# A change to a kernel

A Trainium2 kernel in Tile. Each change is traced through the code before it is run; then its result is given, and at the end why.

## The inputs

From the reference program:

~~~python
D_MODEL = 1024
BATCH = 1
SEQ = 1024
DEPTH = 2
GRID_W = 64
CTX_LEN = 256
N_EVEN = (DEPTH + 1) // 2
N_ODD = DEPTH // 2
EPS = 1e-6
CONV_W = 4
LRU_WIDTH = D_MODEL // 2
LRU_BLOCKS = 8
LRU_BLOCK = LRU_WIDTH // LRU_BLOCKS
LRU_C = 8.0
RET_HEADS = 4
RET_DK = D_MODEL // 16
RET_DV = D_MODEL // 8
RET_CHUNK = 128
ROPE_BASE = 10000.0
HG_HEADS = 4
HG_DK = D_MODEL // 8
HG_DV = D_MODEL // 8
GDN_HEADS = 4
GDN_DK = D_MODEL // 8
GDN_DV = D_MODEL // 8
LIN_CHUNK = 64
D_FF = 4 * D_MODEL
EV_SIZES = (LRU_WIDTH, LRU_WIDTH, RET_HEADS * RET_DK, RET_HEADS * RET_DK, RET_HEADS * RET_DV, RET_HEADS * RET_DV)
OD_SIZES = (HG_HEADS * HG_DK, HG_HEADS * HG_DK, HG_HEADS * HG_DK, HG_HEADS * HG_DV, HG_HEADS * HG_DV,
            GDN_HEADS * GDN_DK, GDN_HEADS * GDN_DK, GDN_HEADS * GDN_DV, GDN_HEADS * GDN_DV, 2 * GDN_HEADS, 2 * GDN_HEADS)
EV_IN = sum(EV_SIZES)
OD_IN = sum(OD_SIZES)
MIX_WIDTH = LRU_WIDTH + RET_HEADS * RET_DV
F32 = jnp.float32
~~~

The reference program's inputs, by name, type and shape:

~~~text
x: float32 [1, 1024, 1024]
c: float32 [1, 1024]
ctx: float32 [1, 256, 1024]
c_ctx: float32 [1024]
ada_w: float32 [2, 1024, 6144]
ada_b: float32 [2, 6144]
norm1_g: float32 [2, 1024]
norm2_g: float32 [2, 1024]
mix_w_out: float32 [2, 1024, 1024]
mlp_w1: float32 [2, 1024, 4096]
mlp_w2: float32 [2, 4096, 1024]
ev_w_in: float32 [1, 1024, 2560]
lru_conv_w: float32 [1, 4, 512]
lru_conv_b: float32 [1, 512]
lru_wa: float32 [1, 2, 8, 64, 64]
lru_ba: float32 [1, 2, 512]
lru_wx: float32 [1, 2, 8, 64, 64]
lru_bx: float32 [1, 2, 512]
lru_lambda: float32 [1, 2, 512]
ret_log_gamma: float32 [1, 2, 4]
od_w_in: float32 [1, 1024, 4624]
hg_lb_logits: float32 [2, 1, 512]
gdn_conv_w: float32 [1, 4, 1536]
gdn_a_log: float32 [1, 2, 4]
gdn_dt_bias: float32 [1, 2, 4]
final_g: float32 [1024]
~~~

## The kernel

This version passes the check below. Parts that the changes do not touch are left out, as marked.

~~~python
from contextlib import ExitStack
from itertools import chain
import numpy as np
import concourse.bass as bass
import concourse.tile as tile
from concourse import mybir
from concourse._compat import with_exitstack
F32 = mybir.dt.float32
F32R = mybir.dt.float32r
U8 = mybir.dt.uint8
BF16 = mybir.dt.bfloat16
AF = mybir.ActivationFunctionType
ALU = mybir.AluOpType
MUL, ADD, SUB, MAX = ALU.mult, ALU.add, ALU.subtract, ALU.max
D = 1024
NC_ = 256
NL = 1024
T = NC_ + NL
KT = D // 128
EPS = 1e-6
PADW = T + 6
LATP = NC_ + 3
ALL_CH = ((NC_, 512), (NC_ + 512, 512), (0, NC_))
OUT_CH = ((0, NC_), (NC_, 512), (NC_ + 512, 512))
LAT_CH = ((NC_, 512), (NC_ + 512, 512))
NQ = 16
PRE = 8
class Ctx:
    pass
# ... lines 30 to 36 stand in the diff
    K.wr = ctx.enter_context(tpool(K, "wr", 2))
    K.wp = ctx.enter_context(tpool(K, "wp", 2))
    K.pmm = ctx.enter_context(tc.tile_pool(name="pmm", bufs=4, space=PS))
    K.psm = ctx.enter_context(tc.tile_pool(name="psm", bufs=4, space=PS))
    K.dram = ctx.enter_context(tc.tile_pool(name="dram", bufs=1, space=bass.MemoryType.DRAM))
    cm = K.const.tile([128, 6, 128], F32, name="cm")
    nc.sync.dma_start(out=cm, in_=A["cm"])
    K.ident, K.ones, K.GT, K.LE, K.LT, K.GE = (cm[:, i, :] for i in range(6))
    K.mhalf = K.const.tile([128, 8], F32, name="mhalf")
    nc.vector.memset(K.mhalf, -0.5)
    K.adab = K.const.tile([128, 2, 48], F32, name="adab")
    nc.sync.dma_start(out=K.adab, in_=A["adab"])
    K.gn = K.const.tile([128, 5, KT], F32, name="gn")
    nc.sync.dma_start(out=K.gn, in_=A["gn"])
    K.mod = [K.const.tile([128, 48, 2], F32, name=f"mod{l}") for l in range(2)]
    K.modA = [K.const.tile([128, 2, KT, 2], F32, name=f"modA{l}") for l in range(2)]
    K.ydr = [[K.dram.tile([128, T], F32, name=f"ydr{l}{k}") for k in range(8)] for l in range(2)]
    K.xdr = K.dram.tile([128, KT, NL], F32, name="xdr")
    K.sdr = [[K.dram.tile([128, 4, 512], F32, name=f"sdr{w}{q}") for q in range(NQ)] for w in range(2)]
    K.hop = {p: [K.dram.tile([128, 512], F32, name=f"hop{p}{q}") for q in range(NQ)] for p in range(1, 8)}
    K.p1dr = [K.dram.tile([128, 512], F32, name=f"p1dr{q}") for q in range(PRE)]
    return K
def load_c(K, pool, tmp):
    nc = K.nc
    s = pool.tile([128, 2, D], F32, name="sbc")
    t = pool.tile([128, D], BF16, name="sdummy")
    for w in range(2):
        nc.sync.dma_start(out=s[:, w, :], in_=K.A["cvec"][w:w + 1, :].to_broadcast([128, D]))
        for o in (0, 512):
            th = tmp.tile([128, 512], F32, name="nt", tag="nt", bufs=2)
            nc.scalar.activation(out=th, in_=s[:, w, o:o + 512], func=AF.Sigmoid)
            nc.vector.tensor_tensor(s[:, w, o:o + 512], s[:, w, o:o + 512], th, MUL)
    return s, t
def ada_tile(K, l, ft, sd, which):
    nc = K.nc
    s, dummy = sd
    raw = K.wr.tile([128, KT, 128], F32, name="raw", tag="raw")
    nc.sync.dma_start(out=raw, in_=K.A["adaT"][l, ft].rearrange("p (k c) -> p k c", c=128))
    r = raw.rearrange("p k c -> p (k c)")
    for w in which:
        nc.vector.scalar_tensor_tensor(
            out=dummy, in0=r, scalar=1.0, in1=s[:, w, :], op0=MUL, op1=MUL,
            accum_out=K.mod[l][:, ft, w:w + 1])
def ada_steps(K, l, m, sd, which=(0, 1)):
    nc = K.nc
    for ft in range(m * 8, m * 8 + 8):
        ada_tile(K, l, ft, sd, which)
        if ft == m * 8 + 7:
            w0, w1 = which[0], which[-1] + 1
            md = K.mod[l][:, m * 8:m * 8 + 8, w0:w1]
            nc.vector.tensor_tensor(
                md, md, K.adab[:, l, m * 8:m * 8 + 8].unsqueeze(2).to_broadcast([128, 8, w1 - w0]), ADD)
            if m in (1, 4):
                g = K.gn[:, 2 * l + (m == 4), :].unsqueeze(2).to_broadcast([128, 8, w1 - w0])
                nc.vector.scalar_tensor_tensor(
                    out=K.modA[l][:, int(m == 4), :, w0:w1], in0=md, scalar=1.0, in1=g, op0=ADD, op1=MUL)
        yield
def ada_rows(K, pool, sT, f0):
    nc = K.nc
    ps = K.psm.tile([128, 512], F32, name="sm", tag="sm")
    for g in range(0, KT, 2):
        raw = pool.tile([128, 2, 512], F32, name="adr", tag="adr", bufs=5)
        nc.sync.dma_start(out=raw, in_=K.A["adaw0"][:, g:g + 2, f0 * 128:f0 * 128 + 512])
        for k in range(g, g + 2):
            nc.tensor.matmul(ps[:2, :], sT[:, k, :], raw[:, k - g, :], start=(k == 0), stop=(k == KT - 1))
    row = pool.tile([2, 512], F32, name="adro", tag="adro", bufs=2)
    nc.scalar.activation(out=row, in_=ps[:2, :], func=AF.Copy)
    return row
def ada_cols(K, row, f0):
    nc = K.nc
    pt = K.psm.tile([128, 512], F32, name="sm", tag="sm")
    for i in range(4):
        nc.tensor.transpose(pt[:, 2 * i:2 * i + 2], row[:, i * 128:(i + 1) * 128], K.ident[:2, :2])
    md = K.mod[0][:, f0:f0 + 4, :]
    nc.vector.tensor_tensor(md, pt[:, 0:8].rearrange("p (f w) -> p f w", w=2),
                            K.adab[:, 0, f0:f0 + 4].unsqueeze(2).to_broadcast([128, 4, 2]), ADD)
    if f0 >= 8:
# ... lines 114 to 136 stand in the diff
            self.q.append(wprep(self.K, self.srcs[self.i]))
            self.i += 1
    def get(self):
        w = self.q.pop(0)
        self.fill()
# ... lines 142 to 148 stand in the diff
    out = K.pmm.tile([128, 512], F32, name="mm", tag="mm")[:M, :n]
    for k in range(kn):
        h, lo = H[k][:, c0:c0 + n], L[k][:, c0:c0 + n]
        nc.tensor.matmul(out, w[:, 0, k, :], h, start=(k == 0), stop=False)
        nc.tensor.matmul(out, w[:, 0, k, :], lo, start=False, stop=False)
        nc.tensor.matmul(out, w[:, 1, k, :], h, start=False, stop=(k == kn - 1))
    return out
def rstd_steps(K, pool, xt, c0, n, ready=lambda: KT, evac=True, order=tuple(range(KT)), nb=2):
    nc = K.nc
    while not ready():
        yield
    acc = pool.tile([128, 512], F32, name="nacc", tag="nacc", bufs=nb)
    nc.scalar.activation(out=acc[:, :n], in_=xt[order[0]][:, c0:c0 + n], func=AF.Square)
    for i in range(1, KT):
        d = order[i]
        while ready() <= i:
            yield
        sq = pool.tile([128, 512], F32, name="nsq", tag="nsq", bufs=2)
        nc.scalar.activation(out=sq[:, :n], in_=xt[d][:, c0:c0 + n], func=AF.Square)
        nc.vector.tensor_tensor(acc[:, :n], acc[:, :n], sq[:, :n], ADD)
        yield
    m = n // 128
    ms = K.psm.tile([128, 512], F32, name="sm", tag="sm")
    for c in range(m):
        nc.tensor.matmul(ms[:, c:c + 1], acc[:, c * 128:(c + 1) * 128], K.ones[:, 0:1], start=True, stop=True)
    v = pool.tile([128, 4], F32, name="nv", tag="nv", bufs=2)
    nc.vector.tensor_scalar(out=v[:, :m], in0=ms[:, :m], scalar1=1.0 / D, scalar2=EPS, op0=MUL, op1=ADD)
    nc.gpsimd.tensor_tensor(v[:, :m], v[:, :m], K.mhalf[:, :m], ALU.pow)
    yield
    pb = K.psm.tile([128, 512], F32, name="sm", tag="sm")
    for c in range(m):
        nc.tensor.transpose(pb[:, c * 128:(c + 1) * 128], v[:, c:c + 1].to_broadcast([128, 128]), K.ident)
    if not evac:
        return pb
    rs = pool.tile([128, 512], F32, name="nrs", tag="nrs", bufs=nb)
    nc.scalar.activation(out=rs[:, :n], in_=pb[:, :n], func=AF.Copy)
    return rs
def rstd_cols(K, pool, xt, c0, n):
    g = rstd_steps(K, pool, xt, c0, n)
    while True:
        try:
            next(g)
        except StopIteration as e:
            return e.value
def norm_apply(K, pool, xt, c0, n, sA, sB, H, L, o0, rs, d):
    nc = K.nc
    if True:
# ... lines 196 to 199 left out
        nc.vector.scalar_tensor_tensor(
            out=L[d][:, o0:o0 + n], in0=t[:, :n], scalar=sB(d), in1=H[d][:, o0:o0 + n].bitcast(F32),
            op0=ADD, op1=SUB)
# ... lines 203 to 207 left out
        K.HL = ([K.big.tile([128, T], F32R, name="hH", tag="hH") for _ in range(KT)],
                [K.big.tile([128, T], F32R, name="hL", tag="hL") for _ in range(KT)])
    return K.HL
def seg_copy_pad(K, dst, ps, c0, n):
    o = 2 + c0 if c0 < NC_ else LATP + 2 + c0 - NC_
    K.nc.scalar.activation(out=dst[:, o:o + n], in_=ps, func=AF.Copy)
# ... lines 214 to 218 left out
def conv(K, xp, out, w, b, lo=0, hi=PADW - 3):
    nc = K.nc
    n = hi - lo
    if b is None:
        nc.vector.tensor_scalar(out=out[:, lo:hi], in0=xp[:, lo:hi], scalar1=w(0), scalar2=None, op0=MUL)
    else:
        nc.vector.tensor_scalar(out=out[:, lo:hi], in0=xp[:, lo:hi], scalar1=w(0), scalar2=b, op0=MUL, op1=ADD)
    for i in range(1, 4):
        nc.vector.scalar_tensor_tensor(
            out=out[:, lo:hi], in0=xp[:, lo + i:hi + i], scalar=w(i), in1=out[:, lo:hi], op0=MUL, op1=ADD)
def lru_params(K, pool):
    nc, A = K.nc, K.A
# ... lines 231 to 248 left out
def softplus(K, pool, out, y, shape, tag):
    nc = K.nc
    e = pool.tile(shape, F32, name="spe", tag=tag + "spe")
    s = pool.tile(shape, F32, name="sps", tag=tag + "sps")
    q = pool.tile(shape, F32, name="spq", tag=tag + "spq")
# ... lines 254 to 265 left out
def lru_tile(K, pool, P, j, xp, G):
    nc = K.nc
    NP = PADW - 3
# ... lines 269 to 274 left out
    for d in range(2):
        ri = [pool.tile([128, NP], F32, name=f"lri{g}", tag=f"lri{g}", bufs=1) for g in range(2)]
        for g in range(2):
            for c0, n in segs:
                ps = K.psm.tile([128, 512], F32, name="sm", tag="sm")
                nc.tensor.matmul(ps[:, :n], wab[:, d, g, :], u[:, c0:c0 + n], start=True, stop=True)
                nc.scalar.activation(out=ri[g][:, c0:c0 + n], in_=ps[:, :n], func=AF.Sigmoid,
                                     bias=P.gb[:, d, g, j:j + 1])
        a, v = ri
# ... lines 284 to 302 left out
        hs.append(h)
    hf, hb = hs
    for o, p0, n in ((0, 0, NC_), (NC_, LATP, NL)):
        nc.vector.tensor_tensor(hf[:, p0:p0 + n], hf[:, p0:p0 + n], hb[:, p0:p0 + n], ADD)
        nc.vector.tensor_tensor(G[:, o:o + n], hf[:, p0:p0 + n], G[:, o:o + n], MUL)
    nc.sync.dma_start(out=K.ydr[0][j], in_=G[:, :T])
def tok_major(K, src, o_of_chunk, dst, nch, evac):
    nc = K.nc
    for g in range(0, nch, 4):
        m = min(4, nch - g)
        ps = K.psm.tile([128, 512], F32, name="sm", tag="sm")
        for c in range(m):
            o = o_of_chunk(g + c)
            nc.tensor.transpose(ps[:, c * 128:(c + 1) * 128], src[:, o:o + 128], K.ident)
        evac(g, m, ps)
def ret_params(K, pool):
    nc, A = K.nc, K.A
# ... lines 320 to 360 left out
def ret_pair(K, pool, P, p, q, k, v):
# ... lines 362 to 364 left out
    for hh in range(2):
# ... lines 366 to 368 left out
        for g, m in CH_GROUPS:
# ... lines 370 to 372 left out
            src = ps[:, :m * 128].rearrange("p (c f) -> p c f", f=128)[:, :, r0:r0 + 64]
            for d in range(2):
                nc.vector.tensor_scalar(out=kd[:, g:g + m, d, :], in0=src, scalar1=P.kd[:, h, d:d + 1],
                                        scalar2=None, op0=MUL)
        vt = pool.tile([128, 10, 128], F32, name="rvt", tag="rvt", bufs=1)
        for g, m in CH_GROUPS:
# ... lines 379 to 381 left out
            nc.scalar.activation(out=vt[:, g:g + m, :], in_=ps[:, :m * 128], func=AF.Copy)
# ... lines 383 to 389 left out
        ordf = list(range(10))
        ordb = [1, 0, 9, 8, 7, 6, 5, 4, 3, 2]
        for g, m in CH_GROUPS:
# ... lines 393 to 398 left out
            nc.scalar.activation(out=snap[0:64, g + 1:g + 1 + nf, :], in_=ps3[0:64, :nf, :], func=AF.Copy)
            if g == 0:
                nc.scalar.activation(out=snap[64:128, 9, :], in_=ps3[64:128, 0, :], func=AF.Copy)
                nc.scalar.activation(out=snap[64:128, 0, :], in_=ps3[64:128, 1, :], func=AF.Copy)
            else:
                lo = 1 if g == 2 else 0
                nc.scalar.activation(out=snap[64:128, g + lo - 1:g + m - 1, :], in_=ps3[64:128, lo:m, :], func=AF.Copy)
# ... lines 406 to 409 left out
        for g, m in CH_GROUPS:
# ... lines 411 to 423 left out
            st = pool.tile([128, 4, 6], F32, name="rst", tag="rst", bufs=2)
            mv = pool.tile([128, 4, 2], F32, name="rmv", tag="rmv", bufs=2)
            for c in range(m):
                nc.vector.bn_stats(out=st[:, c, :], in_=po[:, c * 128:(c + 1) * 128])
                nc.vector.bn_aggr(out=mv[:, c, :], in_=st[:, c, :])
# ... lines 429 to 432 left out
            for c in range(m):
                nc.vector.tensor_scalar(out=on[:, c, :], in0=po[:, c * 128:(c + 1) * 128], scalar1=mv[:, c, 0:1],
                                        scalar2=rs[:, c:c + 1], op0=SUB, op1=MUL)
# ... lines 436 to 440 left out
    nc = K.nc
    nc.scalar.activation(out=dst[:, o:o + n], in_=ps, func=AF.Sigmoid)
    nc.vector.tensor_tensor(dst[:, o:o + n], dst[:, o:o + n], ps, MUL)
def copy_evac(K, dst, ps, o, n):
    K.nc.scalar.activation(out=dst[:, o:o + n], in_=ps, func=AF.Copy)
def acc_x(K, l, m, d, xt, ps, c0, n):
    wi = 1 if c0 < NC_ else 0
    with K.tc.high_priority(offset=100):
        K.nc.vector.scalar_tensor_tensor(out=xt[d][:, c0:c0 + n], in0=ps, scalar=K.mod[l][:, 8 * m + d, wi:wi + 1],
                                     in1=xt[d][:, c0:c0 + n], op0=MUL, op1=ADD)
    K.nacc += 1
    tick(K)
def gemm2(K, l, m, ws, rhs, xt, c0, n):
    nc = K.nc
    for d in range(KT):
        ps = K.pmm.tile([128, 512], F32, name="mm", tag="mm")
        o = ps[:, :n]
        last = len(ws) - 1
        for f, w in enumerate(ws):
            gH, gL = (t[:, c0:c0 + n] for t in rhs[f])
            nc.tensor.matmul(o, w[:, 0, d, :], gH, start=(f == 0), stop=False)
            nc.tensor.matmul(o, w[:, 0, d, :], gL, start=False, stop=False)
            nc.tensor.matmul(o, w[:, 1, d, :], gH, start=False, stop=(f == last))
        acc_x(K, l, m, d, xt, o, c0, n)
def to_hl(K, y, k, c0, n, o=None):
    nc = K.nc
    H, L = hl_tiles(K)
    o = c0 if o is None else o
    nc.scalar.activation(out=H[k][:, c0:c0 + n], in_=y[:, o:o + n], func=AF.Copy)
    nc.vector.tensor_tensor(L[k][:, c0:c0 + n], y[:, o:o + n], H[k][:, c0:c0 + n].bitcast(F32), SUB)
def out_proj(K, npool, l, xt, groups):
    H, L = hl_tiles(K)
    ws = WStream(K, [K.A["wout"][l, d] for d in range(KT)] * len(groups), K.wx)
    for i, chs in enumerate(groups):
        ws.side = int(i == 0)
        for d in range(KT):
            w = ws.get()
            for c0, n in chs:
                acc_x(K, l, 2, d, xt, gemm(K, w, H, L, c0, n), c0, n)
        drain(K)
        queue(K, len(chs) * 5 // 2, *(norm_steps(K, npool, l, 1, xt, c0, n) for c0, n in chs))
def mlp_up(K, pool, w, H, L, gH, gL, c0, n):
    nc = K.nc
    ps = gemm(K, w, H, L, c0, n)
    r = pool.tile([128, 512], F32, name="gr", tag="gr", bufs=2)
# ... lines 486 to 492 stand in the diff
    H, L = hl_tiles(K)
    NB = 16
    A = K.A
    def srcs(b):
        return [A["w1"][l, 2 * b], A["w1"][l, 2 * b + 1], A["w2"][l, 2 * b], A["w2"][l, 2 * b + 1]]
    seq = [(0, chunks[:n0]), (0, chunks[n0:])] + [(b, chunks) for b in range(1, NB - 2)]
    seq += [(b, chs) for chs in tail for b in (NB - 2, NB - 1)]
    ws = WStream(K, [w for b, _ in seq for w in srcs(b)], K.wx)
    hid = [(pool.tile([128, T], F32R, name=f"gH{f}"), pool.tile([128, T], F32R, name=f"gL{f}")) for f in range(2)]
    for i, (b, chs) in enumerate(seq):
        if i == 1:
            drain(K)
        ws.side = int(i > 1)
        for f in range(2):
            w = ws.get()
            for c0, n in chs:
                mlp_up(K, pool, w, H, L, hid[f][0], hid[f][1], c0, n)
                tick(K)
        w2 = [ws.get(), ws.get()]
        for c0, n in chs:
            if b == NB - 1 and c0 + n == T:
                K.nacc = 0
                queue(K, 3, urgent(K, after(c0, n, lambda: K.nacc)))
            gemm2(K, l, 5, w2, hid, xt, c0, n)
            if b == NB - 1 and c0 + n < T:
                queue(K, 2, after(c0, n, lambda: KT))
    drain(K)
class Shifted:
    def __init__(self, t, o):
        self.t, self.o = t, o
    def __getitem__(self, ix):
        p, c = ix
        return self.t[p, c.start - self.o:c.stop - self.o]
def tpool(K, name, bufs=1, side=None):
    return K.tc.tile_pool(name=name, bufs=bufs, side=side, reuse_waits="tile")
class scope:
    def __init__(self, K, name, npx, nw):
        self.K, self.name, self.npx, self.nw = K, name, npx, nw
    def __enter__(self):
        K = self.K
        self.st = ExitStack()
        K.px = self.st.enter_context(tpool(K, "px" + self.name, self.npx))
        K.wx = self.st.enter_context(tpool(K, "wx" + self.name, 1)) if self.nw > 2 else None
    def __exit__(self, *a):
        self.st.close()
def norm_steps(K, pool, l, half, xt, c0, n, ready=lambda: KT):
    H, L = hl_tiles(K)
# ... lines 540 to 545 left out
def urgent(K, g):
    while True:
        with K.tc.high_priority(offset=300):
            if next(g, g) is g:
                return
        yield
def queue(K, rate, *gens):
    K.rate, K.bg = rate, chain(K.bg, *gens)
def tick(K):
    for _ in range(K.rate):
        next(K.bg, None)
def drain(K):
    for _ in K.bg:
# ... lines 559 to 562 left out
def layer0_in(K, e0, dbg):
    nc, A = K.nc, K.A
    H, L = hl_tiles(K)
    apool = e0.enter_context(tpool(K, "ada"))
    K.sr = e0.enter_context(tpool(K, "sr", 2))
    with tpool(K, "n0") as np_:
# ... lines 569 to 574 left out
        def load(c0, n):
            for d in range(KT):
                nc.sync.dma_start(out=xt[d][:, c0:c0 + n], in_=A["xT"][:, d, c0:c0 + n])
# ... lines 578 to 588 left out
        load(*ALL_CH[0])
# ... lines 590 to 592 left out
        load(*ALL_CH[1])
# ... lines 594 to 599 left out
        ws = WStream(K, [A["evw"][f] for f in order], K.wx)
        ada_cols(K, q4, 4)
        load(*ALL_CH[2])
# ... lines 603 to 607 left out
        todo = [(0, m, (0, 1)) for m in (2, 3, 4, 5)]
        todo += [(1, m, (0, 1) if m < 2 else (0,)) for m in (1, 0, 2, 3, 4, 5)]
        K.side = chain.from_iterable(ada_steps(K, l, m, sd, wh) for l, m, wh in todo)
    if dbg == "h0":
        return H, L
    with tpool(K, "t1") as p1:
        P = lru_params(K, p1)
        for j in range(4):
            ws.side = 3 * (j > 0)
# ... lines 617 to 619 left out
            wx, wg = ws.get(), ws.get()
            for c0, n in ALL_CH:
                seg_copy_pad(K, xp, gemm(K, wx, H, L, c0, n), c0, n)
                nc.scalar.activation(out=G[:, c0:c0 + n], in_=gemm(K, wg, H, L, c0, n), func=AF.Gelu_apprx_tanh)
            lru_tile(K, p1, P, j, xp, G)
    with tpool(K, "t2") as p2:
        P = ret_params(K, p2)
        os_ = []
        for p in range(2):
            ws.side = 1
            ts = []
            for i in range(4):
                t = K.px.tile([128, PADW], F32, name="px", tag="px")
                w = ws.get()
                for c0, n in ALL_CH:
                    copy_evac(K, t, gemm(K, w, H, L, c0, n), c0, n)
                ts.append(t)
# ... lines 637 to 639 left out
        ws.side = 0
        for h in range(4):
            z = K.px.tile([128, PADW], F32, name="px", tag="px")
            w = ws.get()
# ... lines 644 to 646 left out
            ys.append(z)
# ... lines 648 to 653 left out
    K.side2 = wsum_steps(K, 1)
# ... lines 655 to 657 left out
        for c0, n in OUT_CH:
# ... lines 659 to 665 left out
    with tpool(K, "t4") as p4:
# ... lines 667 to 675 left out
        for _ in chain(K.side, K.side2):
# ... lines 677 to 679 left out
    nc, A = K.nc, K.A
# ... lines 681 to 695 left out
def gdn_gates(K, pool, tmp, P, H, L):
    nc, A = K.nc, K.A
    raw = tmp.tile([128, KT, 16], F32, name="graw")
    nc.sync.dma_start(out=raw, in_=A["odg"])
    w = tmp.tile([128, 2, KT, 16], F32R, name="gw")
    nc.scalar.activation(out=w[:, 0], in_=raw, func=AF.Copy)
    nc.vector.tensor_tensor(w[:, 1], raw, w[:, 0].bitcast(F32), SUB)
    gt = tmp.tile([16, T], F32, name="ggt")
    for c0, n in ALL_CH:
        copy_evac(K, gt, gemm(K, w, H, L, c0, n, M=16), c0, n)
# ... lines 706 to 741 left out
def conv_silu(K, pool, xp, cw, lo, hi):
    nc = K.nc
    u = pool.tile([128, PADW - 3], F32, name="cu", tag="cu", bufs=1)
    conv(K, xp, u, cw, None, lo, hi)
    for o in range(lo, hi, 512):
        e = min(hi, o + 512)
        nc.scalar.activation(out=xp[:, o:e], in_=u[:, o:e], func=AF.Sigmoid)
        nc.vector.tensor_tensor(xp[:, o:e], u[:, o:e], xp[:, o:e], MUL)
def gdn_spill(K, h, slot, g, m, src):
    K.nc.sync.dma_start(out=K.rec[h][g:g + m, :, slot, :].rearrange("c p t -> p c t"), in_=src)
def gdn_stage1(K, pool, P, h, q, k):
# ... lines 753 to 757 left out
    NP = PADW - 3
    spill = lambda slot, g, m, src: gdn_spill(K, h, slot, g, m, src)
# ... lines 760 to 762 left out
    for g, m in CH_GROUPS:
# ... lines 764 to 769 left out
        st = pool.tile([128, 4, 128], F32, name="gst", tag="gst", bufs=2)
        nc.scalar.activation(out=st[:, :m, :], in_=v3(ps, m), func=AF.Copy)
        spill(2, g, m, st[:, :m, :])
# ... lines 773 to 787 left out
    for g, m in CH_GROUPS:
        Ds = []
        for d, (lhs, msk) in enumerate(((K.GT, K.LE), (K.LT, K.GE))):
# ... lines 791 to 797 left out
            Ds.append(Dd)
        if g >= 2:
# ... lines 800 to 803 left out
            for d in range(2):
                st = pool.tile([128, 4, 128], F32, name="gst", tag="gst", bufs=2)
                nc.vector.tensor_tensor(st[:, :m], v3(ps, m), Ds[d][:, :m], MUL)
                spill(5 + 2 * d, g, m, st[:, :m])
# ... lines 808 to 825 left out
        for b in range(4):
            r = slice(32 * b, 32 * b + 32)
            nc.scalar.activation(out=Wd[r, g:g + m], in_=Wn[r, :m, r], func=AF.Copy)
# ... lines 829 to 852 left out
def gdn_values(K, pool, P, h, v, lr):
    nc = K.nc
    ri = pool.tile([128, 10], F32, name="gri", tag="gri", bufs=2)
    nc.scalar.activation(out=ri, in_=lr, func=AF.Sqrt)
# ... lines 857 to 859 left out
    for g, m in CH_GROUPS:
        ps = sm()
        st = pool.tile([128, 4, 128], F32, name="gst", tag="gst", bufs=2)
        for c in range(m):
            o = pad_chunk(g + c)
            nc.tensor.transpose(ps[:, c * 128:(c + 1) * 128], v[:, o:o + 128], K.ident)
            nc.scalar.activation(out=st[:, c], in_=ps[:, c * 128:(c + 1) * 128], func=AF.Copy, scale=ri[:, g + c:g + c + 1])
        gdn_spill(K, h, 3, g, m, st[:, :m])
def gdn_levels(K, pool, P, h):
# ... lines 869 to 874 left out
    for g, m in CH_GROUPS:
# ... lines 876 to 891 left out
        nc.scalar.activation(out=PT[:, :m], in_=v3(psT, m), func=AF.Copy)
        nc.vector.copy_predicated(PT[:, :m], B3(P.odd, m), Bt)
        nc.scalar.activation(out=Q[:, :m], in_=v3(psB, m), func=AF.Copy)
        nc.scalar.activation(out=Bt, in_=v3(psB, m), func=AF.Copy)
        nc.vector.copy_predicated(Q[:, :m], B3(P.odd, m), F)
        for lev in range(2):
            if lev == 1:
                Q, E = lv(), lv()
                nc.scalar.activation(out=E[0:64, :m], in_=F[0:64], func=AF.Copy)
                nc.scalar.activation(out=E[64:128, :m], in_=Bt[64:128], func=AF.Copy)
                nc.scalar.activation(out=Q[0:64, :m], in_=Bt[0:64], func=AF.Copy)
                nc.scalar.activation(out=Q[64:128, :m], in_=F[64:128], func=AF.Copy)
# ... lines 904 to 907 left out
                nc.scalar.activation(out=PT[:, :m], in_=v3(psT, m), func=AF.Copy)
# ... lines 909 to 923 left out
def gdn_stage2(K, pool, fpool, P, h, keep=None):
# ... lines 925 to 930 left out
    def load(h, d, i):
        c = ORD[d][i]
        t = pool.tile([128, 6, 128], F32, name="grec", tag=f"grec{d}", bufs=2)
        r = K.rec[h][c]
        if d == 0:
            nc.sync.dma_start(out=t, in_=r[:, 0:6]) if c >= 2 else (
                nc.sync.dma_start(out=t[:, 0:1], in_=r[:, 0:1]), nc.sync.dma_start(out=t[:, 2:5], in_=r[:, 2:5]))
        else:
            if c >= 2:
                nc.sync.dma_start(out=t[:, 0:4], in_=r[:, 0:4])
                nc.sync.dma_start(out=t[:, 4:6], in_=r[:, 6:8])
            else:
                nc.sync.dma_start(out=t[:, 0:1], in_=r[:, 0:1])
                nc.sync.dma_start(out=t[:, 2:4], in_=r[:, 2:4])
                nc.sync.dma_start(out=t[:, 4:5], in_=r[:, 6:7])
        return t
    recs = {(h, d): load(h, d, 0) for h, d in chains}
    for i in range(10):
        for h, d in chains:
            R = recs[h, d]
            if i < 9:
                recs[h, d] = load(h, d, i + 1)
# ... lines 953 to 966 left out
            if i < 9:
                nc.scalar.activation(out=w2, in_=ps[:, 1], func=AF.Copy, scale=P.s2[:, h, c, d:d + 1])
                nc.tensor.matmul(ps[:, 2], R[:, 2], w2, start=True, stop=True)
            if c >= 2:
# ... lines 971 to 975 left out
                if c not in seen[h]:
                    seen[h][c] = 1
                    nc.scalar.activation(out=oc, in_=ps[:, 3], func=AF.Copy, scale=P.eg[:, c, col:col + 1])
# ... lines 979 to 990 left out
            if d == 1 and i in (7, 9):
                sl, idx = (slice(1, 3), (2, 3, 4, 5)) if i == 7 else (slice(0, 4, 3), (0, 1, 6, 7))
                quad = lambda t: t.rearrange("p (a t) -> p a t", a=4)[:, sl]
                ot = yield from finish_heads(K, fpool, oacc[h].rearrange("p (a b) t -> p a b t", b=2)[:, sl],
                                  lambda c: oacc[h][:, idx[c]], 1.0 / 128,
                                  P.eq[:, h].rearrange("p (a b) -> p a b", b=2)[:, sl],
                                  None if keep is not None else quad(K.ydr[1][4 + h][:, NC_:T]), quad(K.zdr[h]),
                                  3 if keep is None else 4)
                if keep is not None:
                    keep.append((ot, sl))
            yield
def finish_heads(K, pool, o4, oc, sc, bias4, dst, zsrc=None, nb=3):
# ... lines 1003 to 1005 left out
    if zsrc is not None:
# ... lines 1007 to 1013 left out
    if bias4 is None:
# ... lines 1015 to 1018 left out
    on = pool.tile([128, 2, 2, 128], F32, name="fon", tag="s2k", bufs=nb)
# ... lines 1020 to 1024 left out
    if zsrc is None:
        ot = fot()
        nc.scalar.activation(out=ot, in_=pt, func=AF.Copy)
    else:
        nc.vector.tensor_tensor(ot, ot, pt, MUL)
    if dst is not None:
        nc.sync.dma_start(out=dst, in_=pair(ot, 256))
    return ot
def gla_params(K, pool):
    nc, A = K.nc, K.A
    P = Ctx()
    lo = pool.tile([128, 8], F32, name="hlo")
    nc.gpsimd.dma_start(out=lo, in_=A["hlb"])
    e = pool.tile([128, 8], F32, name="hle")
    nc.vector.tensor_tensor(e, lo, lo, SUB)
# ... lines 1040 to 1045 left out
    nc.vector.tensor_tensor(P.lb, e, e, SUB)
# ... lines 1047 to 1054 left out
def gla_head(K, pool, P, h, q, sf, sb, v, late):
# ... lines 1056 to 1059 left out
    for g, m in CH_GROUPS:
# ... lines 1061 to 1064 left out
        nc.scalar.activation(out=vt[:, g:g + m, :], in_=v3(ps, m), func=AF.Copy)
# ... lines 1066 to 1070 left out
    for d, src in enumerate((sf, sb)):
        nc.vector.tensor_scalar(out=src[:, :T], in0=src[:, :T], scalar1=P.om[:, 4 * d + h:4 * d + h + 1],
                                scalar2=P.lb[:, 4 * d + h:4 * d + h + 1], op0=MUL, op1=ADD)
    def group(g, m):
# ... lines 1075 to 1078 left out
        F = [src[:, t0:t0 + n] for src in (sf, sb)]
# ... lines 1080 to 1082 left out
        if lat:
            Qd = pool.tile([128, 2, 512], F32, name="hQ", tag="hQ", bufs=2)
            X.append(Qd)
# ... lines 1086 to 1095 left out
            nc.scalar.activation(out=sc, in_=v3(ps, m), func=AF.Copy)
            scs[g] = sc
        s = 1
        for lev in range(7):
            if lat:
# ... lines 1101 to 1105 left out
                nc.scalar.activation(out=km.rearrange("p (n e s) -> p n e s", e=2, s=s), in_=mix(Kd, 0, n), func=AF.Copy)
# ... lines 1107 to 1123 left out
        for c0 in range(0, m, 2):
# ... lines 1125 to 1130 left out
            nc.scalar.activation(out=kt, in_=v3(ps, 4), func=AF.Copy)
            kts.append((c0, kt))
        for c0, kt in kts:
# ... lines 1134 to 1138 left out
            nc.scalar.activation(out=incs[:, :, g + c0:g + c0 + 2, :].rearrange("p d c v -> p c d v"),
                                 in_=ps.rearrange("p (c d v) -> p c d v", c=2, d=2), func=AF.Copy)
# ... lines 1141 to 1151 left out
    for g, m in CH_GROUPS[1:]:
# ... lines 1153 to 1162 left out
        next(f)
        late.append(f)
def drive(*gens):
    gens = list(gens)
    while gens:
        for g in list(gens):
            if next(g, gens) is gens:
# ... lines 1170 to 1172 left out
def z_tile(K, pool, w, k, tag, bufs):
    H, L = hl_tiles(K)
    for c0, n in LAT_CH:
        zt = pool.tile([128, 512], F32, name="zt", tag=tag, bufs=bufs)
        silu_evac(K, zt, gemm(K, w, H, L, c0, n), 0, n)
        K.nc.sync.dma_start(out=K.zdr[k][:, c0 - NC_:c0 - NC_ + n], in_=zt)
def layer1(K, dbg, out):
    nc, tc, A = K.nc, K.tc, K.A
    H, L = hl_tiles(K)
    K.sc0.__exit__()
    K.rec = [K.dram.tile([10, 128, 8, 128], F32, name=f"rec{h}") for h in range(4)]
    K.sysd = [K.dram.tile([2, 128, 10, 32], F32, name=f"sysd{h}") for h in range(4)]
    K.sysr = [K.dram.tile([80, 32, 32], F32, name=f"sysr{h}") for h in range(4)]
    K.wdr = [K.dram.tile([128, 10, 128], F32, name=f"wdr{h}") for h in range(4)]
    K.zdr = [K.dram.tile([128, NL], F32, name=f"zdr{h}") for h in range(4)]
    with scope(K, "b", 6, 2), tpool(K, "gp") as gp:
# ... lines 1189 to 1192 left out
        with tpool(K, "wx1") as K.wx, ExitStack() as e1:
            order = [f + h for h in range(4) for f in (24, 20, 28, 32)]
            ws = WStream(K, [A["odw"][f] for f in order], K.wx)
            def pre(*which):
                ts = []
                for i in which:
# ... lines 1199 to 1204 left out
                    ts.append((t, ws.get(), i))
# ... lines 1206 to 1210 left out
            for h in range(4):
# ... lines 1212 to 1223 left out
                z_tile(K, p1, ws.get(), h, "gst", 2)
        order = [f + h for h in range(4) for f in (12, 4, 8, 0)] + [16, 17, 18, 19]
        ws = WStream(K, [A["odw"][f] for f in order], ahead=1)
        with tpool(K, "g2", side="right") as p2:
# ... lines 1228 to 1233 left out
            for h in range(4):
                v, sf, sb, q = (npx() for _ in range(4))
                w = ws.get()
# ... lines 1237 to 1239 left out
                for t in (sf, sb):
                    w = ws.get()
                    for c0, n in ALL_CH:
                        nc.scalar.activation(out=t[:, c0:c0 + n], in_=gemm(K, w, H, L, c0, n), func=AF.Sigmoid)
                w = ws.get()
# ... lines 1245 to 1253 left out
                for _ in gla:
                    ns2 += RS2
                    while ns2 >= 1:
                        ns2 -= 1
                        next(s2, None)
            flush()
            for _ in s2:
                pass
        xs = ExitStack()
        xpool = xs.enter_context(tpool(K, "xl", side="right"))
        xt = [Shifted(xpool.tile([128, NL], F32, name=f"xl{d}"), NC_) for d in range(KT)]
        p3 = es.enter_context(tpool(K, "g3"))
        keep = []
        for _ in gdn_stage2(K, p2s, p3, P, 3, keep):
            pass
        ys = []
        for k in range(4):
            z = npx()
            w = ws.get()
            for c0, n in LAT_CH:
                silu_evac(K, z, gemm(K, w, H, L, c0, n), c0, n)
            o = npx()
            nc.gpsimd.dma_start(out=o[:, NC_:T], in_=K.ydr[1][k][:, NC_:T])
            nc.vector.tensor_tensor(z[:, NC_:T], z[:, NC_:T], o[:, NC_:T], MUL)
            ys.append((k, z))
        for k in (4, 5, 6):
            o = npx()
            nc.gpsimd.dma_start(out=o[:, NC_:T], in_=K.ydr[1][k][:, NC_:T])
            ys.append((k, o))
        for c0, n in LAT_CH:
            for k, y in ys:
                to_hl(K, y, k, c0, n)
        if dbg == "y1":
            for k, y in ys:
                nc.sync.dma_start(out=K.ydr[1][k][:, NC_:T], in_=y[:, NC_:T])
        wo = lambda c: [A["wout"][1, d] for d in range(KT)]
        ws = WStream(K, wo(0) + [A["wout"][1, :, :, 7, :].rearrange("d p c -> p d c")] + wo(1))
        for c0, n in LAT_CH:
            for d in range(KT):
                nc.gpsimd.dma_start(out=xt[d][:, c0:c0 + n], in_=K.xdr[:, d, c0 - NC_:c0 - NC_ + n])
        c0, n = LAT_CH[0]
        for d in range(KT):
            acc_x(K, 1, 2, d, xt, gemm(K, ws.get(), H, L, c0, n, kn=7), c0, n)
        for ot, sl in keep:
            quad = lambda t: t[:, NC_:T].rearrange("p (a t) -> p a t", a=4)[:, sl]
            o3 = ot.rearrange("p (a t) -> p a t", a=2)
            if dbg == "y1":
                nc.sync.dma_start(out=quad(K.ydr[1][7]), in_=o3)
            nc.scalar.activation(out=quad(H[7]), in_=o3, func=AF.Copy)
            nc.vector.tensor_tensor(quad(L[7]), o3, quad(H[7]).bitcast(F32), SUB)
        es.close()
    if dbg in ("y1", "gla"):
        xs.close()
        return
    with tpool(K, "top") as tp:
# ... lines 1309 to 1318 stand in the diff
            c0, n = LAT_CH[1]
            for d in range(KT):
                acc_x(K, 1, 2, d, xt, gemm(K, ws.get(), H, L, c0, n), c0, n)
            drain(K)
            ws = WStream(K, src)
            queue(K, 2, st_norm(K, np_, 1, xt, 1, ops))
            for q in range(PRE):
                first_quad(K, pp, ws.get(), q, ops)
            drain(K)
        xs.close()
        K.wx = xs.enter_context(tpool(K, "wx7", side="right"))
        K.wl.append(K.wx)
        rx = xs.enter_context(tpool(K, "rx7", 2, side="right"))
        K.rl += [K.wr, rx, rx]
        with tpool(K, "hid") as hp:
            for q in range(NQ):
                up_quad(K, hp, ws, q, ops)
    with tpool(K, "xm") as xp_, tpool(K, "wx8", 2) as wx8, tpool(K, "n8") as np_:
        xt = [Shifted(xp_.tile([128, NL], F32, name=f"xm{d}"), NC_) for d in range(KT)]
        down(K, 1, xt, wx8, rx, lambda c0, n, ready, order: final(K, np_, xt, out, c0, n, ready, order))
# ... lines 1339 to 1345 stand in the diff
            src = K.A[("w1", "w2")[i]][l, 2 * q + f].rearrange("p (s k) c -> p s k c", s=2)[:, :, 2 * hf:2 * hf + 2]
            nc.gpsimd.dma_start(out=raw[:, 4 * f:4 * f + 4].rearrange("p (s k) c -> p s k c", s=2), in_=src)
        return raw
    raw = load(*todo[0])
    yield
    for n, (i, q, hf) in enumerate(todo):
        b = [raw[:, 2 * j:2 * j + 2] for j in range(4)]
        a11, a12, a21, a22 = b if i == 0 else (b[0], b[2], b[1], b[3])
        tt = nc.vector.tensor_tensor
        tt(a22, a21, a22, ADD)
        tt(a21, a11, a21, SUB)
        tt(a11, a22, a11, SUB)
        tt(a12, a12, a11, SUB)
        nc.gpsimd.dma_start(out=K.sdr[i][q][:, :, 256 * hf:256 * hf + 256],
                            in_=raw.rearrange("p (j k) c -> p j (k c)", j=4))
        if n + 1 < len(todo):
            raw = load(*todo[n + 1])
        yield
def up_ops(K, pool):
    H, L = hl_tiles(K)
    t0, t1 = ((c0, c0 + n) for c0, n in LAT_CH)
    cut = lambda k, t: (H[k][:, t[0]:t[1]], L[k][:, t[0]:t[1]])
    ops = {1: [cut(k, t0) for k in range(4)], 2: [cut(k + 4, t0) for k in range(4)],
           3: [cut(k + 4, t1) for k in range(4)], 5: [cut(k, t1) for k in range(4)]}
    for p in (4, 6, 7):
        ops[p] = [tuple(pool.tile([128, 512], F32R, name=f"to{p}{k}{i}") for i in range(2)) for k in range(4)]
    return ops
def split(K, x, op, b=None):
    nc = K.nc
    h, lo = op
    if b is None:
        nc.scalar.activation(out=h, in_=x, func=AF.Copy)
        nc.vector.tensor_tensor(lo, x, h.bitcast(F32), SUB)
    else:
        nc.scalar.activation(out=h, in_=x, func=AF.Identity, bias=b)
        nc.vector.scalar_tensor_tensor(out=lo, in0=x, scalar=b, in1=h.bitcast(F32), op0=ADD, op1=SUB)
def st_norm(K, pool, l, xt, ci, ops):
    nc = K.nc
    c0, n = LAT_CH[ci]
    sA, sB = norm_args(K, l, 1, 0)
    for d in range(KT):
        nc.gpsimd.dma_start(out=K.xdr[:, d, c0 - NC_:c0 - NC_ + n], in_=xt[d][:, c0:c0 + n])
    rs = yield from rstd_steps(K, pool, xt, c0, n, nb=1)
    yield
    x = lambda d, i: xt[d][:, LAT_CH[i][0]:LAT_CH[i][0] + n]
# ... lines 1391 to 1400 left out
    nc.vector.tensor_tensor(df, m[:, 4:8], m[:, 0:4], SUB)
    for j in range(4):
        x11, x12, x21, x22 = x(j, 0), x(j, 1), x(j + 4, 0), x(j + 4, 1)
        stt = lambda out, a, s, b: nc.vector.scalar_tensor_tensor(out=out, in0=a, scalar=s, in1=b, op0=ADD, op1=SUB)
        scale(j)
        nc.vector.tensor_tensor(x11, x12, x11, SUB)
# ... lines 1407 to 1421 left out
def up_prod(K, ps, w, half, op, first, last):
    nc = K.nc
    for k in range(4):
        h, lo = op[k]
        i = 4 * half + k
        nc.tensor.matmul(ps, w[:, 0, i, :], h, start=(first and k == 0), stop=False, skip_group_check=True)
        nc.tensor.matmul(ps, w[:, 0, i, :], lo, start=False, stop=False, skip_group_check=True)
        nc.tensor.matmul(ps, w[:, 1, i, :], h, start=False, stop=(last and k == 3), skip_group_check=True)
    tick(K)
def mm_tile(K):
    return K.pmm.tile([128, 512], F32, name="mm", tag="mm")
def sq_relu(K, dst, src):
    nc = K.nc
    nc.scalar.activation(out=dst, in_=src, func=AF.Relu)
    nc.scalar.activation(out=dst, in_=dst, func=AF.Square)
def first_pair(K, pool, w, q, ops, between=lambda p1: None):
# ... lines 1438 to 1440 left out
    p1 = pool.tile([128, 512], F32, name="sp1", tag="sp1", bufs=2)
    nc.scalar.activation(out=p1, in_=b1, func=AF.Copy)
    between(p1)
    up_prod(K, b1, w, 1, ops[2], False, True)
    h11 = pool.tile([128, 512], F32, name="sh11", tag="sh11", bufs=2)
# ... lines 1446 to 1450 left out
    K.nc.gpsimd.dma_start(out=K.p1dr[q], in_=p1)
def up_quad(K, pool, ws, q, ops):
    nc = K.nc
    til = lambda nm, b: pool.tile([128, 512], F32, name=nm, tag=nm, bufs=b)
    tt = nc.vector.tensor_tensor
# ... lines 1456 to 1458 left out
    def p6(p1):
        nonlocal b2, w
        w = ws.get()
        b2 = mm_tile(K)
        up_prod(K, b2, w, 0, ops[6], True, False)
        tt(u2, b2, p1, ADD)
    def p5():
        nonlocal w3, b3
        w3 = ws.get()
        b3 = mm_tile(K)
        up_prod(K, b3, w3, 0, ops[5], True, False)
    w, w3 = None, None
    if q < PRE:
        p1, h11 = til("sp1", 2), til("sh11", 2)
        nc.sync.dma_start(out=p1, in_=K.p1dr[q])
        nc.sync.dma_start(out=h11, in_=K.hop[1][q])
        p6(p1)
        p5()
        up_prod(K, b2, w, 1, ops[7], False, False)
        tt(u3, b2, p1, ADD)
        tt(h22, b3, u3, ADD)
        b4 = mm_tile(K)
        up_prod(K, b4, ws.get(), 0, ops[3], True, True)
        tt(u2, b3, u2, ADD)
        tt(h12, b4, u2, ADD)
        up_prod(K, b2, w3, 1, ops[4], False, True)
        tt(h21, b2, p1, ADD)
    else:
        p1, h11 = first_pair(K, pool, ws.get(), q, ops, p6)
        up_prod(K, b2, w, 1, ops[7], False, False)
        tt(u3, b2, p1, ADD)
        p5()
        tt(h22, b3, u3, ADD)
        up_prod(K, b2, w3, 1, ops[4], False, True)
        tt(h21, b2, p1, ADD)
        up_prod(K, b3, ws.get(), 0, ops[3], False, True)
        tt(h12, b3, u2, ADD)
    for h in (h22, h21, h12):
        sq_relu(K, h, h)
    t1, t2, t3, t4 = (til(f"st{i}", 1) for i in range(1, 5))
    tt(t1, h12, h11, SUB)
    tt(t3, h22, h12, SUB)
    tt(t2, h22, t1, SUB)
    tt(t4, h21, t2, SUB)
    for p, t in ((2, h21), (3, h22), (5, t1), (7, t3), (6, t2), (4, t4)):
        nc.gpsimd.dma_start(out=K.hop[p][q], in_=t)
def down(K, l, xt, wx, rx, after):
    nc, A = K.nc, K.A
    w2 = A["w2"]
    order = (1, 6, 2, 7, 5, 4, 3)
    def wop(p, q):
        s = lambda i: K.sdr[1][q][:, i].rearrange("p (k c) -> p k c", c=128)
        return {1: lambda: w2[l, 2 * q][:, 0:4], 2: lambda: w2[l, 2 * q + 1][:, 0:4],
                4: lambda: w2[l, 2 * q + 1][:, 4:8], 6: lambda: s(0), 7: lambda: s(1), 3: lambda: s(2),
                5: lambda: s(3)}[p]()
    src = [[(0, 4, wop(p, q)), (4, 8, K.hop[p][q].rearrange("p (k c) -> p k c", c=128))]
           for p in order for q in range(NQ)]
    ws = WStream(K, src, K.wx, wx, wx, ahead=3)
    K.rl = [K.wr, K.wr, rx, rx]
    for c0, n in LAT_CH:
        for d in range(KT):
            nc.sync.dma_start(out=xt[d][:, c0:c0 + n], in_=K.xdr[:, d, c0 - NC_:c0 - NC_ + n])
    (a0, n), (a1, _) = LAT_CH
    bank = {}
    def acc(key, d0, c0):
        for d in range(4):
            acc_x(K, l, 5, d0 + d, xt, bank[key][d], c0, n)
    for p in order:
        key = "B" if p in (6, 7, 4) else "A"
        if p in (1, 6, 5):
            bank[key] = [mm_tile(K) if key == "A" else K.psm.tile([128, 512], F32, name="sm", tag="sm")
                         for _ in range(4)]
        if p == 3:
            queue(K, 1, after(a0, n, lambda: KT, tuple(range(KT))))
        for q in range(NQ):
            w = ws.get()
            rh, rl = (w[:, i, 4:8].rearrange("p k c -> p (k c)") for i in range(2))
            for d in range(4):
                o = bank[key][d]
                nc.tensor.matmul(o, w[:, 0, d, :], rh, start=(p in (1, 6, 5) and q == 0), stop=False, skip_group_check=True)
                nc.tensor.matmul(o, w[:, 0, d, :], rl, start=False, stop=False, skip_group_check=True)
                nc.tensor.matmul(o, w[:, 1, d, :], rh, start=False, stop=(p in (2, 4, 3) and q == NQ - 1),
                                 skip_group_check=True)
            tick(K)
        if p == 1:
            for d0, c0 in ((0, a1), (4, a1), (4, a0)):
                acc("A", d0, c0)
        elif p == 6:
            acc("B", 0, a1)
        elif p == 2:
            acc("A", 0, a0)
        elif p == 7:
            acc("B", 4, a1)
        elif p == 5:
            acc("A", 4, a1)
        elif p == 4:
            acc("B", 4, a0)
        else:
            drain(K)
            K.nacc = 4
            queue(K, 3, urgent(K, after(a1, n, lambda: K.nacc, (4, 5, 6, 7, 0, 1, 2, 3))))
            acc("A", 0, a1)
            drain(K)
def final(K, pool, xt, out, c0, n, ready, order=tuple(range(KT))):
    nc = K.nc
    rs = yield from rstd_steps(K, pool, xt, c0, n, ready, False, order)
    for d in order:
# ... lines 1566 to 1570 left out
def hybrid_kernel(ctx, tc, A, out, dbg=None, D_=None):
    K = setup(ctx, tc, A)
    nc = K.nc
    K.sc0 = scope(K, "a", 8, 3)
# ... lines 1575 to 1591 left out
    if dbg == "h0":
        H, L = r
# ... lines 1594 to 1602 left out
    else:
        layer1(K, dbg, out)
        if dbg == "g1":
            for h in range(4):
                for sl in range(8):
                    lo = 2 if sl in (1, 5, 7) else 0
                    nc.sync.dma_start(out=D_["drec"][h, lo:, :, sl], in_=K.rec[h][lo:, :, sl])
# ... lines 1610 to 1615 left out
def kernel(**inputs):
# ... lines 1617 to 1620 left out
    aps = {n: nc.dram_tensor(n, a.shape, F32, kind="ExternalInput").ap() for n, a in arrays.items()}
# ... lines 1622 to 1627 left out
def host_arrays(I):
    f4 = np.float32
    I = {k: np.asarray(v) for k, v in I.items()}
    A = {}
# ... lines 1632 to 1640 left out
    def ftiles(w):
        k, f = w.shape
        return w.reshape(k // 128, 128, f // 128, 128).transpose(2, 1, 0, 3)
    A["wout"] = np.stack([ftiles(I["mix_w_out"][l]) for l in range(2)])
    A["w1"] = np.stack([ftiles(I["mlp_w1"][l]) for l in range(2)])
# ... lines 1646 to 1672 left out
    for lev in range(7):
        w = 1 << lev
        hm.append((l_ // (2 * w) == i_ // (2 * w)) & (l_ // w != i_ // w))
# ... lines 1676 to 1692 left out
~~~

## The check

Each version is built for the chip and then run in the instruction-level simulator with its race detector on. The run must end, and the outputs must be finite and agree with the reference within bounds. A version can fail by a data race, a semaphore race, a deadlock, NaN or inf, wrong values, a read of memory that it has not written, or a refusal by the build. The simulator fills memory that was never written with NaN and refuses most reads of bytes that still belong to an earlier tile. Tile gives a tile its slot at its first write; tiles of one tag take their slots in the order in which the code first writes them, while other ready work may be reordered; a deadlock over slots is found when the kernel is built. The race detector takes semaphore waits and drains, with what follows from them, as order. Queue order serves between TensorE's matmuls and transposes, except in the row-tile case below; on another engine it does not order a compute instruction's write after an earlier compute instruction's read, whatever the distance. It also counts as data races, when nothing orders them, two engines on one PSUM bank and 32-partition quadrant, reads included; two matmuls from different row tiles of one tiling mode into one bank and quadrant; and two Pool instructions in which different Q7 cores both read or both write the same 16 partitions, the cores being counted from each operand's start partition. A wait on an engine's compute instruction covers its earlier compute instructions. Most reads of SBUF or PSUM bytes last written under another tensor's name are refused, padding included.

## Change 1, to the kernel above

~~~diff
--- before.py
+++ after.py
@@ -30,7 +30,7 @@
 def setup(ctx, tc, A):
     K = Ctx()
     nc = K.nc = tc.nc
-    K.tc, K.A, K.side, K.side2, K.bg, K.rate, K.nacc = tc, A, iter(()), iter(()), iter(()), 0, 0
+    K.tc, K.A, K.side, K.side2, K.bg, K.rate, K.nacc, K.last = tc, A, iter(()), iter(()), iter(()), 0, 0, None
     PS = bass.MemoryType.PSUM
     K.const = ctx.enter_context(tc.tile_pool(name="const", bufs=1))
     K.big = ctx.enter_context(tc.tile_pool(name="big", bufs=8))
@@ -114,23 +114,47 @@
         nc.vector.scalar_tensor_tensor(
             out=K.modA[0][:, 0, f0 - 8:f0 - 4, :], in0=md, scalar=1.0,
             in1=K.gn[:, 0, f0 - 8:f0 - 4].unsqueeze(2).to_broadcast([128, 4, 2]), op0=ADD, op1=MUL)
+def rawt(K):
+    t = K.rl[K.ri % len(K.rl)].tile([128, KT, 128], F32, name="raw", tag="raw")
+    K.ri += 1
+    return t
 def wprep(K, src):
     nc = K.nc
-    pool, rp = K.wl[K.wi % len(K.wl)], K.rl[K.wi % len(K.rl)]
+    pool = K.wl[K.wi % len(K.wl)]
     K.wi += 1
-    raw = rp.tile([128, KT, 128], F32, name="raw", tag="raw")
-    parts = src if isinstance(src, list) else [(0, KT, src)]
-    for lo, hi, ap in parts:
-        nc.sync.dma_start(out=raw[:, lo:hi], in_=ap)
-    n = parts[-1][1]
+    if callable(src):
+        raw = src()
+    else:
+        parts = src if isinstance(src, list) else [(0, KT, src)]
+        raw = rawt(K)[:, :parts[-1][1]]
+        for lo, hi, ap in parts:
+            nc.sync.dma_start(out=raw[:, lo:hi], in_=ap)
+    n = raw.shape[1]
     w = pool.tile([128, 2, KT, 128], F32R, name="w", tag="w")
-    nc.scalar.activation(out=w[:, 0, :n], in_=raw[:, :n], func=AF.Copy)
-    nc.vector.tensor_tensor(w[:, 1, :n], raw[:, :n], w[:, 0, :n].bitcast(F32), SUB)
+    nc.scalar.activation(out=w[:, 0, :n], in_=raw, func=AF.Copy)
+    nc.vector.tensor_tensor(w[:, 1, :n], raw, w[:, 0, :n].bitcast(F32), SUB)
     return w
+def quad_srcs(K, l, q, first):
+    st = {}
+    tt = K.nc.vector.tensor_tensor
+    def load(f):
+        st[f] = rawt(K)
+        K.nc.sync.dma_start(out=st[f], in_=K.A["w1"][l, 2 * q + f])
+        return st[f]
+    def sums():
+        a = st[0] if first else load(0)
+        b = load(1)
+        s = rawt(K)
+        tt(s[:, 4:8], a[:, 0:4], b[:, 0:4], SUB)
+        tt(b[:, 0:4], b[:, 0:4], b[:, 4:8], ADD)
+        tt(s[:, 0:4], b[:, 0:4], a[:, 0:4], SUB)
+        tt(a[:, 4:8], a[:, 4:8], s[:, 0:4], SUB)
+        return s
+    return ([lambda: load(0)] if first else []) + [sums, lambda: st[1], lambda: st[0][:, 4:8]]
 class WStream:
     def __init__(self, K, srcs, *extra, ahead=2):
         self.K, self.srcs, self.ahead, self.side = K, list(srcs), ahead, 0
-        self.q, self.i, K.wi, K.wl, K.rl = [], 0, 0, [K.wp, K.wp, *extra], [K.wr]
+        self.q, self.i, K.wi, K.ri, K.wl, K.rl = [], 0, 0, 0, [K.wp, K.wp, *extra], [K.wr]
         self.fill()
     def fill(self):
         while self.i < len(self.srcs) and len(self.q) < self.ahead:
@@ -142,7 +166,9 @@
         for _ in range(self.side):
             with self.K.tc.high_priority(offset=-30):
                 next(self.K.side, None)
-                next(self.K.side2, None)
+                if self.K.last is not None:
+                    with self.K.tc.issue_after(self.K.last):
+                        next(self.K.side2, None)
         return w
 def gemm(K, w, H, L, c0, n, M=128, kn=KT):
     nc = K.nc
@@ -486,7 +512,7 @@
     nc.scalar.activation(out=r[:, :n], in_=ps, func=AF.Relu)
     nc.scalar.activation(out=r[:, :n], in_=r[:, :n], func=AF.Square)
     nc.scalar.activation(out=gH[:, c0:c0 + n], in_=r[:, :n], func=AF.Copy)
-    nc.vector.tensor_tensor(gL[:, c0:c0 + n], r[:, :n], gH[:, c0:c0 + n].bitcast(F32), SUB)
+    K.last = nc.vector.tensor_tensor(gL[:, c0:c0 + n], r[:, :n], gH[:, c0:c0 + n].bitcast(F32), SUB).ins
 def mlp(K, pool, l, xt, chunks, n0, tail, rate, after):
     nc = K.nc
     K.rate = rate
@@ -1309,10 +1335,7 @@
         ops = up_ops(K, tp)
         src = [A["w1"][1, 2 * q] for q in range(PRE)]
         for q in range(NQ):
-            a, b = A["w1"][1, 2 * q], A["w1"][1, 2 * q + 1]
-            blk = lambda i: K.sdr[0][q][:, i].rearrange("p (k c) -> p k c", c=128)
-            src += [] if q < PRE else [a]
-            src += [[(0, 4, blk(0)), (4, 8, blk(2))], [(0, 4, blk(3)), (4, 8, b[:, 4:8])], [(0, 4, blk(1))]]
+            src += quad_srcs(K, 1, q, q >= PRE)
         with tpool(K, "n6") as np_, tpool(K, "pre") as pp:
             gemm2(K, 1, 2, [ws.get()], [(H[7], L[7])], xt, c0, n)
             queue(K, 3, st_norm(K, np_, 1, xt, 0, ops))
@@ -1339,7 +1362,7 @@
     xs.close()
 def wsum_steps(K, l):
     nc = K.nc
-    todo = [(i, q, hf) for q in range(NQ) for i in range(2) for hf in range(2)]
+    todo = [(1, q, hf) for q in range(NQ) for hf in range(2)]
     def load(i, q, hf):
         raw = K.sr.tile([128, KT, 128], F32, name="sraw", tag="sraw")
         for f in range(2):
~~~

### Trace

1. The diff, hunk by hunk.
   - `setup`: adds the Python field `K.last = None`.
   - `rawt`: takes a `raw` tile (tag "raw", [128, 8, 128] F32) from `K.rl[K.ri % len(K.rl)]` and advances `K.ri`.
   - `wprep`: accepts a callable source that returns an SBUF view. `n` is now `raw.shape[1]`.
   - `quad_srcs`: builds the weight sums of one quad in SBUF with four VectorE ops over three `raw` tiles a, b, s.
   - `WStream`: resets `K.ri` with `K.wi`.
   - `get`: steps `K.side2` only when `K.last` is set, inside `issue_after(K.last)`.
   - `mlp_up`: stores the last VectorE instruction.
   - `layer1`: replaces DRAM block reads from `K.sdr[0]` by `quad_srcs`.
   - `wsum_steps`: `todo` keeps only i = 1.

2. The sums, old against new. In `wsum_steps` with i = 0, `a11, a12, a21, a22` are f0 low, f0 high, f1 low, f1 high.
   - Old blocks: blk3 = a21+a22, blk2 = a11-a21, blk0 = blk3-a11, blk1 = a12-blk0. Old sources: [blk0, blk2], [blk3, b high], [blk1].
   - New: `s[:, 4:8]` = a low - b low = blk2; `b[:, 0:4]` = b low + b high = blk3; `s[:, 0:4]` = blk3 - a low = blk0; `a[:, 4:8]` = a high - blk0 = blk1.
   - `s[:, 4:8]` reads b low before the second op overwrites it, and b high is left intact. The sources s, `st[1]`, `st[0][:, 4:8]` carry the old blocks in the old order, so the values match.

3. Is `a` altered before its raw use? With `first`, `load(0)` is split into `w` by an earlier `wprep`, and `a[:, 4:8]` is overwritten only in `sums`, later in program order; Tile tracks that write after the read. For q < PRE, `sums` loads a again. Operands are SBUF fp32 on VectorE with both inputs starting at partition 0, so no different-quadrant pair arises. Closed.

4. `K.sdr[0]` and `todo`. The only printed reader of `K.sdr[0]`, `blk`, is removed. `down` reads `K.sdr[1]`, which i = 1 still writes: 16 quads times 2 halves. The old loop had 64 work items and the new one has 32. `for _ in chain(K.side, K.side2)` runs whatever remains, so skipped steps while `K.last` is None are not lost. Closed.

5. `issue_after`. It adds an edge from `K.last` to instructions traced inside the block on that engine, VectorE. `K.last` is already traced, so the edge points backward in program order and forms no cycle by itself. Closed.

6. Pool slots. How many `raw` tiles must be live together, and how many slots serve them?
   - `K.wr = ctx.enter_context(tpool(K, "wr", 2))`: two slots for tag "raw".
   - `WStream.__init__` sets `K.rl = [K.wr]` and `K.ri = 0`. The later `K.rl += [K.wr, rx, rx]` stands after the `with tpool(K, "n6")` block and after `xs.close()`.
   - After the extension: rl is wr, wr, rx, rx, and three consecutive `rawt` calls put at most two tiles in each pool, with the previous quad's reads all earlier in program order. That phase has room.
   - Question: does any `sums` run before the extension, with `[K.wr]` alone?

7. Run the stream by hand. `src` begins with `[A["w1"][1, 2 * q] for q in range(PRE)]`, items 0 to 7. For q = 0, `first` is false, so item 8 is `sums`, item 9 is `lambda: st[1]` and item 10 is `lambda: st[0][:, 4:8]`.
   - `ws = WStream(K, src)`, ahead 2: `fill` preps items 0 and 1; tiles from wr, ri = 2.
   - `for q in range(PRE): first_quad(K, pp, ws.get(), q, ops)`: each `get` pops one and preps one. q = 0 preps item 2, q = 3 preps item 5, q = 5 preps item 7 (ri = 8).
   - q = 6: pops item 6, and `fill` preps item 8. `callable(src)` is true, so `sums()` of quad 0 is called here, with `K.rl` still `[K.wr]` of length 1.
   - q = 7: preps item 9, `st[1]`.
   - Only then come `drain(K)`, `xs.close()` and the extension of `K.rl`. So item 8 takes a, b and s all from `K.wr`.

8. Trace item 8 over two slots. Items 6 and 7 used one slot each; those are released once their `wprep` reads end.
   - `load(0)`: a is first written by its DMA and takes one slot.
   - `load(1)`: b is first written by its DMA and takes the other.
   - `s = rawt(K)`, then `tt(s[:, 4:8], a[:, 0:4], b[:, 0:4], SUB)`: the first write of s, which needs a slot of tag "raw" in wr. Both are held.
   - Can a be released first? Its remaining accesses include this very op, `tt(s[:, 0:4], b[:, 0:4], a[:, 0:4], SUB)`, `tt(a[:, 4:8], a[:, 4:8], s[:, 0:4], SUB)`, and item 10's `wprep`. They read or depend on s.
   - Can b be released first? It is read by this op and by the op that forms `s[:, 0:4]`, and it is split again in item 9. These too follow s.
   - So s waits for a or b, and the release of each waits for instructions that use s.

9. Could another slot serve? A tile's slot comes from the pool of its `tile()` call; the rx pool is not yet entered when `sums` runs, and `K.wl` extends only the `w` pools. Could reordering help? Slots are given at first writes in code order, a before b before s, and s's first op needs both a and b loaded. No order escapes the cycle. The finding stands: a three-tile chain over two slots.

10. Other places, briefly. `wprep` with a list source slices `rawt(K)[:, :parts[-1][1]]`; for `kn=7` the list form is not used and n remains 8. In `down` each source takes one raw tile, so the four-entry rotation set after its constructor serves as before. The 4-block source gives n = 4, and `up_prod` with half 0 reads only `w[:, 0:2, 0:4]`, so no unwritten block is read.

11. Weighing. Values, tracked hazards and the DRAM removal all close. The slot cycle at item 8 does not depend on the schedule and is met while the kernel is built, before anything is simulated. The forecast is a deadlock over the "raw" slots of `wr`.

Verdict before the run: it deadlocks (chance of passing: 4 in 100).

### Result

The version deadlocked.

~~~text
DeadlockException: Deadlock detected!
Tile raw_20896 (needed by I-20897, InstTensorTensor from kernel.py::148) is waiting for a slot of tag 'raw' (without tag= or offset=, a tile's tag is its name) of pool 'wr' (bufs=2); all of that tag's slots are held by raw_20892, raw_20894.
Tile raw_21150 (needed by I-21151, InstDMACopy from kernel.py::142) is waiting for a slot of tag 'raw' (without tag= or offset=, a tile's tag is its name) of pool 'rx7' (bufs=2); all of that tag's slots are held by raw_21032, raw_21148.
Tile sp1_21243 (needed by I-21245, InstDMACopy from kernel.py::1496) is waiting for a slot of tag 'sp1' (without tag= or offset=, a tile's tag is its name) of pool 'hid' (bufs=2); all of that tag's slots are held by sp1_21011, sp1_21127.
Tile sh11_21244 (needed by I-21246, InstDMACopy from kernel.py::1497) is waiting for a slot of tag 'sh11' (without tag= or offset=, a tile's tag is its name) of pool 'hid' (bufs=2); all of that tag's slots are held by sh11_21012, sh11_21128.
If the tiles on a line above must be live at the same time, raise bufs= for their tag or give some of them another tag.
  line 1646, in kernel: with tile.TileContext(nc) as tc:
~~~

## Trying a fix

Step 8 found this. `raw_20896`, needed by the `InstTensorTensor` at line 148, is s in `sums`; `raw_20892` and `raw_20894` are a and b, holding both slots of `wr`. The `rx7`, `sp1` and `sh11` lines wait behind it. The repair must keep `sums` out of the stream until `K.rl` includes `rx`.

~~~diff
--- before.py
+++ after.py
@@ -1335,6 +1335,4 @@
         ops = up_ops(K, tp)
         src = [A["w1"][1, 2 * q] for q in range(PRE)]
-        for q in range(NQ):
-            src += quad_srcs(K, 1, q, q >= PRE)
         with tpool(K, "n6") as np_, tpool(K, "pre") as pp:
             gemm2(K, 1, 2, [ws.get()], [(H[7], L[7])], xt, c0, n)
@@ -1354,4 +1352,7 @@
         rx = xs.enter_context(tpool(K, "rx7", 2, side="right"))
         K.rl += [K.wr, rx, rx]
+        for q in range(NQ):
+            ws.srcs += quad_srcs(K, 1, q, q >= PRE)
+        ws.fill()
         with tpool(K, "hid") as hp:
             for q in range(NQ):
~~~

The first eight sources leave `K.ri` at 8. Every `sums` then rotates over wr, wr, rx, rx, so its three tiles take at most two slots of either pool, and the previous quad's last reads precede them in code. The 24 + 32 later sources match the `get` calls. No pool grows. The `w` rotation shifts, but at most two `w` tiles must be live together. A fault hidden behind the deadlock is the main risk. Chance of passing: 86 in 100.

The patched version passed the check.

The run confirms that `sums` no longer meets two slots alone; the patched version was not run on a chip. The patch cures the fault and keeps the whole change. In code order, items 8 and 9 are now prepared after the last two `first_quad` calls instead of within them. Holding `sums` back was one repair, not the only possible one as "must" above has it: the message also names a larger `bufs=` or another tag. The stream in `down` also starts on `wr` alone, but there each source takes one tile, so nothing needs mending.

## Why change 1 failed

A tile's slot is held until its last access, so tiles that are live together need that many slots in the pools that they draw from when they are made; the message and the code give this rule. Before the change each source took one "raw" tile, whose last reads stood in its own `wprep`, so two slots of `wr` served any look-ahead.

On a chip. The build stops while the instructions are being ordered, so no program exists and nothing reaches a chip.

The trace in hindsight. The forecast of a deadlock was right, and steps 7 and 8 decided it. Recounted, the 8 plain loads bring `K.ri` to 8, and the block algebra of step 2 and the 64 against 32 work items of step 4 agree with the code. The result settles step 9's doubt: no reordering or other pool rescued the cycle. The message's `rx7` line does not contradict step 6: from `K.ri` 11, quad 1 draws rx, wr, wr and quad 2 rx, rx, wr, so quad 2's second tile likely waits on quad 1's first, itself stuck behind `wr`. The patched version passed with the rotation that step 6 describes and no larger pool. The deciding lines were printed, and no second fault showed.

To carry over. When a prefetching stream's source becomes a callable that takes several tiles of one tag, work out at which `get` the look-ahead calls it and which pools its rotation holds then, and compare the tiles live together with `bufs`.
